# A change to a kernel

A Trainium2 kernel in raw Bass. Each change is traced through the code before it is run; then its result is given, and at the end why.

## The inputs

From the reference program:

~~~python
D_MODEL = 1024
BATCH = 1
SEQ = 256
DEPTH = 2
HEAD_DIM = 64
H_A = 8
KV_RANK = 128
H_IDX = 8
D_IDX = 64
TOPK_MAX = 256
H_B = 8
Q_BLOCK = 128
N_BUCKETS = 32
T5_MAX_DIST = 128
G_C = 8
CHUNK = 128
C_WIDTH = G_C * HEAD_DIM
G_D = 8
D_WIDTH = G_D * HEAD_DIM
CONV_W = 3
D_FF = 2816
N_EVEN = (DEPTH + 1) // 2
N_ODD = DEPTH // 2
ALPHA = (2.0 * DEPTH) ** 0.25
BETA = (8.0 * DEPTH) ** -0.25
LN_EPS = 1e-5
EVEN_WIDTHS = (H_A * HEAD_DIM, KV_RANK, H_IDX * D_IDX, D_IDX, H_IDX,
               H_B * HEAD_DIM, H_B * HEAD_DIM, H_B * HEAD_DIM, H_B)
ODD_WIDTHS = (C_WIDTH, C_WIDTH, D_WIDTH, D_WIDTH, D_WIDTH)
EVEN_PROJ = sum(EVEN_WIDTHS)
ODD_PROJ = sum(ODD_WIDTHS)
EVEN_MIX = H_A * HEAD_DIM + H_B * HEAD_DIM
ODD_MIX = C_WIDTH + D_WIDTH
F32 = jnp.float32
N_MIXERS = 4
GRID_W = 64
MEM_LEN = 256
NORM_EPS = 1e-6
ATT_HEADS = 16
ATT_KV_HEADS = 4
ATT_HEAD_DIM = D_MODEL // ATT_HEADS
ATT_Q_W = ATT_HEADS * ATT_HEAD_DIM
ATT_KV_W = ATT_KV_HEADS * ATT_HEAD_DIM
WINDOW = 128
def setup_inputs(seed=0):
    out = dict(first_inputs(seed))
    for name, value in second_inputs(seed + 1).items():
        if name != "x":
            out[name + "_2"] = value
    return out
def setup_inputs(seed=0):
    import zlib
    import numpy as np
    out = dict(_drawn_inputs(seed))
    spreads = {}
    factors = {'od_sgu_g': 25.086,
     'a_sink_2': 8.0,
     'b_lb_logits_2': 8.0,
     'ffn_conv_b_2': 3.322,
     'od_sgu_b': 2.695}
    for name, (base, spread) in spreads.items():
        noise = np.random.default_rng([zlib.crc32(name.encode()), seed]).standard_normal(out[name].shape)
        drawn = base * np.exp(spread * noise) if base else spread * noise
        out[name] = jnp.asarray(drawn.astype(out[name].dtype))
    for name, factor in factors.items():
        out[name] = (out[name] * factor).astype(out[name].dtype)
    return out
~~~

## The kernel

This version passes the check below. Parts that the changes do not touch are left out, as marked.

~~~python
from contextlib import ExitStack
import numpy as np
import concourse.bass as bass
from concourse import mybir
F32 = mybir.dt.float32
F32R = mybir.dt.float32r
BF16 = mybir.dt.bfloat16
I32 = mybir.dt.int32
ALU = mybir.AluOpType
ACT = mybir.ActivationFunctionType
AX = mybir.AxisListType
ALPHA = 4.0 ** 0.25
# ... lines 13 to 26 left out
        up, down = ("up1", "down1") if kind == 1 else ("up2", "down2")
# ... lines 28 to 69 left out
SCHED, FIRST, FILL = schedule()
NTILE = len(SCHED)
SPLIT = [m for m in range(NTILE) if SCHED[m][0][:3] != "mem"]
PLACE = {m: i for i, m in enumerate(SPLIT)}
DONE = [0] * NTILE
# ... lines 75 to 77 left out
    DONE[_m] = _n
for _m in range(NTILE - 2, -1, -1):
    if SCHED[_m][3] == 0:
        DONE[_m] = DONE[_m + 1]
# ... lines 82 to 85 left out
LAST = [FIRST["ev_o"] + 3, ffn_down(0, 10), FIRST["od_o"] + 3, ffn_down(1, 10),
# ... lines 87 to 94 left out
NEXT = [l + len(f) + 1 for l, f in zip(LAST, FILL)]
MS0 = {"even": 0, 0: 8, "odd": 30, 1: 38, "window": 60, 2: 72, "hgrn": 94, 3: 106}
CC = {}
# ... lines 98 to 103 left out
PC = {}
# ... lines 105 to 112 left out
        self.sem, self.n = sem, 0
    def up(self):
        self.n += 1
        return self.sem
# ... lines 117 to 130 left out
def program(nc, T, out):
    with ExitStack() as ctx:
        pe, ve, ac, po, sp = nc.tensor, nc.vector, nc.scalar, nc.gpsimd, nc.sync
# ... lines 134 to 142 left out
        XS = sb("XS", [128, 8, 512], F32R)
        MS = sb("MS", [128, 12, 512], F32R)
# ... lines 145 to 155 left out
        bank = [ctx.enter_context(nc.psum_tensor(f"ps{i}", [128, 512], F32)) for i in range(8)]
        accs = [[bank[0], bank[1]], [bank[2], bank[3]]]
# ... lines 158 to 161 left out
        MEM = ar[:, ARENA - 2048:ARENA].rearrange("p (k t) -> p k t", k=8)
        MK = [ar[:, a:a + 1024] for a in (8240, 10306)]
        MV = [ar[:, a + 1024:a + 2048] for a in (8240, 10306)]
        def C(name, rows=128):
            a, b = CC[name]
            return cc[0:rows, a:b]
# ... lines 168 to 180 left out
        w_hi, w_lo_p, w_lo_v, w_done = sem("w_hi"), sem("w_lo_p"), sem("w_lo_v"), sem("w_done")
        dv, aa, pp = mark("dv"), mark("aa"), mark("pp")
# ... lines 183 to 191 left out
        ms_hi, ms_lo = mark("ms_hi"), mark("ms_lo")
# ... lines 193 to 214 left out
        def high_part(m):
            if m in PLACE:
                p, w = PLACE[m], SCHED[m][2]
                if m == 0:
                    ac.wait_ge(d_w0, 16)
                    ac.activation(whi[0][:, 0:1024], raw[0][:, 0:1024], ACT.Copy).then_inc(w_hi0)
                    landed(ac, 0)
                    ac.activation(whi[0][:, 1024:2048], raw[0][:, 1024:2048], ACT.Copy).then_inc(w_hi)
                    return
                landed(ac, m)
                if p >= NSPLIT:
                    ac.wait_ge(w_done, DONE[SPLIT[p - NSPLIT]])
                ac.activation(parts_of(m)[0][:, 0:w], raw[m % NRAW][:, 0:w], ACT.Copy).then_inc(w_hi)
# ... lines 228 to 235 left out
        def low_part_dve(m):
            if m in PLACE and (not POOLT[m] or SHARED[m]):
                r, (hi, lo), w = raw[m % NRAW], parts_of(m), SCHED[m][2]
                if m == 0:
                    a, b = slice(0, 1024), slice(1024, 2048)
                    ve.wait_ge(w_hi0, 1)
                    ve.tensor_tensor(lo[:, a], r[:, a], hi[:, a].bitcast(F32), ALU.subtract).then_inc(w_lo0)
                    ve.wait_ge(w_hi, 1)
                    ve.tensor_tensor(lo[:, b], r[:, b], hi[:, b].bitcast(F32), ALU.subtract).then_inc(w_lo_v)
# ... lines 245 to 247 left out
                ve.tensor_tensor(lo[:, c], r[:, c], hi[:, c].bitcast(F32), ALU.subtract).then_inc(w_lo_v)
        ahead = {"act": 0, "pool": 0, "dve": 0, "sp": 0}
        def act_weights(m):
            while ahead["act"] <= min(m, NTILE - 1):
                high_part(ahead["act"])
                ahead["act"] += 1
# ... lines 254 to 257 left out
        def dve_weights(m):
            while ahead["dve"] <= min(m, NTILE - 1):
                low_part_dve(ahead["dve"])
                ahead["dve"] += 1
# ... lines 262 to 265 left out
        def weights(m):
            if POOLT[m]:
                pe.wait_ge(w_lo_p, LOP[m])
            if not POOLT[m] or SHARED[m]:
                pe.wait_ge(w_lo_v, LOV[m])
            return parts_of(m)
        def project(m, o, ready=None, blocks=(0, 1)):
            S = XS
            if m == 0:
                pe.wait_ge(w_lo0, 1)
                hi, lo = parts_of(0)
            else:
                hi, lo = weights(m)
            for i in blocks[:SCHED[m][2] // 1024]:
                d = o[:, 256 * i:256 * i + 256]
                if m == 0 and i == 1:
                    weights(0)
                for k in range(8):
                    if ready and i == 0:
                        ready(k)
                    c = slice(1024 * i + 128 * k, 1024 * i + 128 * k + 128)
                    pe.matmul(d, hi[:, c], S[:, k, 0:256], start=(k == 0), stop=False)
                    pe.matmul(d, hi[:, c], S[:, k, 256:512], start=False, stop=False)
                    last = pe.matmul(d, lo[:, c], S[:, k, 0:256], start=False, stop=(k == 7))
            if blocks[-1] == 1:
                last.then_inc(w_done)
        def accumulate(tiles, S, ks, n, accs, ready, first, last):
            per = 2048 // n
            c = min(n, 512)
            times = SCHED[tiles[-1]][3]
            got = [(i,) + parts_of(m) for i, m in enumerate(tiles)]
            seen = -1
            whole = list(range((n + 511) // 512))
            for tt in range(2):
                if times < 4:
                    parts = [(got, whole)]
                elif tt == 0:
                    parts = [(got[:-1], whole), (got[-1:], [0]), (got[-1:], [1])]
                else:
                    parts = [(got, [0]), (got, [1])]
                for some, hs in parts:
                    for i, hi, lo in some:
                        if i > seen:
                            weights(tiles[i])
                            seen = i
                        for j in range(per):
                            k = ks[i * per + j]
                            ready(k, tt)
                            sh = S[:, k, 128 * tt:128 * tt + 128]
                            sl = S[:, k, 256 + 128 * tt:384 + 128 * tt]
                            begin = first and i == 0 and j == 0
                            end = last and i == len(got) - 1 and j == per - 1
                            for p, (x, w) in enumerate(((sh, hi), (sh, lo), (sl, hi))):
                                for h in hs:
                                    ins = pe.matmul(accs[tt][h][:, 0:c], x, w[:, n * j + c * h:n * j + c * h + c],
                                                    start=(begin and p == 0), stop=(end and p == 2))
                    if times == 4 and len(hs) == 1:
                        ins.then_inc(w_done)
                if times == 2 or (times == 1 and tt == 1):
                    ins.then_inc(w_done)
        def output(m0, K, ready):
            n = K // 2
            for i in range(n - 2):
                accumulate([m0 + i], MS, [2 * i, 2 * i + 1], 1024, accs, ready, i == 0, False)
            accumulate([m0 + n - 2, m0 + n - 1], MS, list(range(K - 4, K)), 1024, accs, ready, False, True)
        def ms_ready(base, place=lambda k: k):
            return lambda k, tt: pe.wait_ge(ms_lo.sem, base + place(k) + 1)
        def xs_both(n):
            def ready(k):
                if k % 4 == 0:
                    pe.wait_ge(xs0.sem, 2 * n + k // 4 + 1)
                    pe.wait_ge(xs1.sem, 2 * n + k // 4 + 1)
            return ready
        def xs_half(n):
            return lambda k, tt: pe.wait_ge((xs1 if tt else xs0).sem, 2 * n + (2 if tt else k // 4 + 1))
        def no_wait(k, tt=0):
            return None
        def ms_high(chunk, src):
            ac.activation(MS[:, chunk, 0:256], src, ACT.Copy).then_inc(ms_hi.up())
        def ms_low(chunk, src):
            ve.wait_ge(ms_hi.sem, ms_lo.n + 1)
            ve.tensor_tensor(MS[:, chunk, 256:512], src, MS[:, chunk, 0:256].bitcast(F32),
                             ALU.subtract).then_inc(ms_lo.up())
        def root_dve(dst, src, scale, eps):
            ve.wait_ge(dv.sem, dv.n)
            ve.tensor_scalar(dst, src, scale, eps, ALU.mult, ALU.add).then_inc(nv.up())
# ... lines 352 to 356 left out
        def newton(dst, src, scale, eps, between=lambda: None):
            n = src.shape[1]
            a, b, y = nw[:, 0:n], nw[:, 16:16 + n], dst
            ve.tensor_scalar(a, src, scale, eps, ALU.mult, ALU.add).then_inc(dv.up())
# ... lines 361 to 386 left out
        def norm_pe(n):
# ... lines 388 to 390 left out
            for tt in range(2):
                for f, i, j in CUTS[n][tt]:
                    fill_pe(n, f, i, j)
                for q in range(2):
# ... lines 395 to 399 left out
                    for i in range(4):
                        k = 4 * q + i
                        last = pe.transpose(o[:, 128 * i:128 * i + 128], rows[:, tt, 128 * k:128 * k + 128], ident)
                    last.then_inc(tp.up())
# ... lines 404 to 407 left out
        def fill_pe(n, f, first, end):
# ... lines 409 to 415 left out
            for x in range(first, end):
                if name == "mem_k":
                    b, k = x // 8, x % 8
                    last = pe.matmul(key_bank(n)[:, 256 * b:256 * b + 256], w[:, 1024 * b + 128 * k:1024 * b + 128 * k + 128],
                                     MEM[:, k, :], start=(k == 0), stop=(k == 7))
                else:
                    tt, k = x // 4, x % 4
                    alone = n != 5
                    last = pe.matmul(bank[6 + tt][:, :], MEM[:, 4 * (i % 2) + k, 128 * tt:128 * tt + 128],
                                     w[:, 512 * k:512 * k + 512], start=(k == 0 and (alone or f == 0)),
                                     stop=(k == 3 and (alone or f == 1)))
            if end == (16 if name == "mem_k" else 8):
                last.then_inc(w_done)
        def fill_act(n):
            for f, m in enumerate(FILL[n]):
                name, i = SCHED[m][0], SCHED[m][1]
                if name == "mem_k":
                    ac.wait_ge(w_done, DONE[m])
                    ac.activation(MK[i // 2][:, 512 * (i % 2):512 * (i % 2) + 512], key_bank(n)[:, :], ACT.Copy).then_inc(f_out.up())
                elif i in (0, 3):
                    ac.wait_ge(w_done, DONE[m])
                    for tt in range(2):
                        ac.activation(MV[i // 2][:, 512 * tt:512 * tt + 512], bank[6 + tt][:, :], ACT.Copy).then_inc(f_out.up())
        def fill_dve(n):
            if n == 3:
                ve.wait_ge(w_done, DONE[FILL[n][0]])
# ... lines 442 to 452 left out
        def xs_act(n, tt):
            for q in range(2):
                hi, lo, bv = xs_views(tt, q)
                ac.wait_ge(tp.sem, 4 * n + 2 * tt + q + 1)
                ac.activation(hi, bv, ACT.Copy).then_inc(xh.up())
        def xs_dve(n, tt):
            for q in range(2):
                hi, lo, bv = xs_views(tt, q)
                ve.wait_ge(xh.sem, 4 * n + 2 * tt + q + 1)
                ve.tensor_tensor(lo, bv, hi.bitcast(F32), ALU.subtract).then_inc((xs1 if tt else xs0).up())
        def layer_norm_dve(n, tt):
            o = 32 * tt
            for h in range(2):
                c = half_rows(h)
                ve.wait_ge(w_done, acc_done(n, tt, h))
# ... lines 468 to 503 left out
        def residual_dve(n, tt):
            def gained(h):
                c = half_rows(h)
                ve.tensor_tensor(yb[:, tt, c], accs[tt][h][:, :], gb[:, 0, c], ALU.mult).then_inc(dv.up())
# ... lines 508 to 550 left out
        def norm_act(n):
# ... lines 552 to 555 left out
            if n == 0:
                ac.wait_ge(g_tp.sem, 1)
                ac.activation(gp[0:32, 0:128], bank[7][0:32, 0:128], ACT.Copy).then_inc(g_cp.up())
# ... lines 559 to 615 left out
        def mem_pe():
            pe.wait_ge(b_out.sem, 8)
            for q in range(4):
                for tt in range(2):
                    pe.wait_ge(m_rw.sem, tt + 1)
                    for i in range(2):
                        k = 2 * q + i
                        last = pe.transpose(bank[q][:, 256 * i + 128 * tt:256 * i + 128 * tt + 128],
                                            gb[:, tt, 128 * k:128 * k + 128], ident)
                last.then_inc(m_tp.up())
        def prelude_pe():
            pe.wait_ge(d_id, 16)
            for tt in range(2):
                pe.wait_ge(d_x[tt], 16)
                for q in range(2):
                    o = bank[x_bank[tt][q]]
                    for i in range(4):
                        k = 4 * q + i
                        last = pe.transpose(o[:, 128 * i:128 * i + 128], xn[:, tt, 128 * k:128 * k + 128], ident)
                    last.then_inc(x_tp.up())
# ... lines 636 to 638 left out
        def prelude_act():
            for tt in range(2):
                for q in range(2):
                    hi, lo, bv = x_views(tt, q)
                    ac.wait_ge(x_tp.sem, 2 * tt + q + 1)
                    ac.activation(hi, bv, ACT.Copy).then_inc(x_hi.up())
            act_weights(1)
        def mem_act():
            ac.wait_ge(d_pc, 16)
            for k in range(8):
                ac.wait_ge(m_tp.sem, k // 2 + 1)
                ac.activation(MEM[:, k, :], bank[k // 2][:, 256 * (k % 2):256 * (k % 2) + 256], ACT.Copy,
                              scale=col("memg", k)).then_inc(m_ev.up())
# ... lines 652 to 655 left out
        def prelude_dve():
            ve.memset(mhalf, -0.5).then_inc(half.up())
            for tt in range(2):
                for q in range(2):
                    hi, lo, bv = x_views(tt, q)
                    ve.wait_ge(x_hi.sem, 2 * tt + q + 1)
                    ve.tensor_tensor(lo, bv, hi.bitcast(F32), ALU.subtract).then_inc(x_lo.up())
# ... lines 663 to 687 left out
        def top_pe(h, base, s, score):
            if h >= 2:
                pe.wait_ge(a_ex.sem, base + h - 1)
            score(s[h % 2]).then_inc(a_sc.up())
        def turn_pe(h, base, t, P, pairs):
            pe.wait_ge(a_nm.sem, base + h + 1)
            if h >= 2:
                pe.wait_ge(a_pt[h % 2].sem, (base + h) // 2)
            p = P[h % len(P)]
            for a, b in pairs:
                last = pe.transpose(t[h % 2][:, b:b + 128], p[:, a:a + 128], ident)
            last.then_inc(a_tn.up())
        def turned_pe(h, base):
            pe.wait_ge(a_pt[h % 2].sem, (base + h) // 2 + 1)
        def top_dve(h, base, s, NM, segs, sink=None):
            nm = NM[h % 4]
            ve.wait_ge(a_sc.sem, base + h + 1)
# ... lines 705 to 715 left out
        def soft_act(h, base, s, P, NM, segs, sink=None):
            nm, p = NM[h % 4], P[h % len(P)]
            ac.wait_ge(a_mx.sem, base + h + 1)
            if h >= len(P):
                ac.wait_ge(a_tn.sem, base + h - len(P) + 1)
# ... lines 721 to 725 left out
        def normal_dve(h, base, P, NM, segs, sink=None):
            nm, p = NM[h % 4], P[h % len(P)]
            ve.wait_ge(a_ex.sem, base + h + 1)
# ... lines 729 to 736 left out
        def copy_act(h, base, t, PT, n):
            if h % 2 == 0:
                ac.wait_ge(a_tn.sem, base + h + 1)
                if h >= 2:
                    ac.wait_ge(a_va.sem, base + h - 1)
                ac.activation(PT[0][:, 0:n], t[0][:, 0:n], ACT.Copy).then_inc(a_pt[0].up())
        def copy_dve(h, base, t, PT, n):
            if h % 2:
                ve.wait_ge(a_tn.sem, base + h + 1)
                if h >= 2:
                    ve.wait_ge(a_va.sem, base + h - 1)
                ve.tensor_copy(PT[1][:, 0:n], t[1][:, 0:n]).then_inc(a_pt[1].up())
        R = Arena(ar)
# ... lines 750 to 757 left out
        S = R(384)
# ... lines 759 to 761 left out
        MB = R(192).bitcast(BF16)
# ... lines 763 to 781 left out
        def even_pe():
# ... lines 783 to 816 left out
            accumulate([ev_], XS, [0, 1, 2, 3], 512, acc, no_wait, True, False)
            accumulate([ev_ + 1], XS, [4, 5, 6, 7], 512, acc, no_wait, False, True)
# ... lines 819 to 853 left out
        def score_b(o, h):
            c = 256 * h
            pe.wait_ge(e_ac.sem, max(AT_QB[h // 2], AT_KB[h // 2]))
            for tt in range(2):
                a, b = esegs[tt]
                pe.matmul(o[:, a:b], QX[:, c + 128 * tt:c + 128 * tt + 128], KX[:, c:c + b - a], start=True, stop=False)
                last = pe.matmul(o[:, b - 128:b], identb, cmb, start=False, stop=True)
            return last
        def pair_free(p):
            if p == 0:
                pe.wait_ge(e_ac.sem, 16)
            if p >= 2:
                pe.wait_ge(ms_lo.sem, E0 + p - 1)
# ... lines 867 to 885 left out
        def score_a(o, h):
# ... lines 887 to 891 left out
            for tt in range(2):
# ... lines 893 to 895 left out
                last = pe.matmul(o[:, a:b], identb, MB[:, a:b], start=False, stop=True)
# ... lines 897 to 914 left out
        def even_act():
            def out_of(m, i, dst, scale=1.0):
                ac.wait_ge(w_done, DONE[m])
                b = bank[4 + [0, 1, 2, 0, 1, 2, 3, 0, 0, 0, 3, 3][m - ea]]
                ac.activation(dst, b[:, 256 * i:256 * i + 256], ACT.Copy, scale=scale).then_inc(e_ac.up())
            def heads_of(m, i, dst, c, scale=1.0):
                ac.wait_ge(w_done, DONE[m])
                b = bank[4 + [0, 1, 2, 0, 1, 2, 3, 0, 0, 0, 3, 3][m - ea]]
                for r in range(2):
                    p = slice(64 * r, 64 * r + 64)
                    ins = ac.activation(dst[p, 512 * c + 256 * r:512 * c + 256 * r + 256], b[p, 256 * i:256 * i + 256], ACT.Copy,
                                        scale=scale)
# ... lines 927 to 933 left out
            for j in range(2):
# ... lines 935 to 937 left out
                ac.wait_ge(w_done, DONE[ea + 1 + j])
                ac.activation(QI[:, 512 * j:512 * j + 512], bank[5 + j][:, :], ACT.Copy, scale=0.125).then_inc(e_ac.up())
# ... lines 940 to 951 left out
            ac.activation(FW[z, :], FW[z, :], ACT.Exp, scale=-1.0).then_inc(aa.up())
# ... lines 953 to 962 left out
            for tt in range(2):
                ac.wait_ge(w_done, DONE[ev_ + 1] - 1 + tt)
                ac.activation(VB[:, 512 * tt:512 * tt + 512], bank[tt][:, :], ACT.Copy).then_inc(e_ac.up())
# ... lines 966 to 968 left out
            for i in range(-2, 22):
# ... lines 970 to 981 left out
                if i == 1:
                    ac.wait_ge(w_done, DONE[eb + 1])
                    ac.activation(QA[:, 256:768], bank[7][:, :], ACT.Copy).then_inc(e_ac.up())
# ... lines 985 to 988 left out
                if 0 <= i - 6 < 8:
# ... lines 990 to 993 left out
                    ac.activation(QL[h % 3], bank[7][:, 0:256], ACT.Copy, scale=0.125).then_inc(e_ql.up())
# ... lines 995 to 998 left out
        def even_dve():
# ... lines 1000 to 1018 left out
            ve.tensor_tensor(S[:, 0:128], S[:, 0:128], C("cmf"), ALU.add).then_inc(dv.up())
            ve.tensor_tensor(S[:, 256:384], S[:, 256:384], C("cmf"), ALU.add).then_inc(dv.up())
# ... lines 1021 to 1039 left out
            ve.tensor_tensor_scan(FW[z, :], C("ones", 104), FZ[z, :], 0.0, ALU.mult, ALU.add).then_inc(dv.up())
# ... lines 1041 to 1097 left out
        R = Arena(ar)
# ... lines 1099 to 1122 left out
        def ffn_act(k):
            act_weights(ffn_up(k, 1) + 1)
            for j in range(22):
# ... lines 1126 to 1128 left out
                ac.wait_ge(w_done, DONE[t])
# ... lines 1130 to 1135 left out
                else:
                    ac.activation(g[:, 0:256], o[:, 0:256], ACT.Identity, scale=w[1],
# ... lines 1138 to 1145 left out
            act_weights(NEXT[2 * k + 1])
        def ffn_dve(k):
            dve_weights(ffn_up(k, 1) + 1)
            for j in range(22):
# ... lines 1150 to 1173 left out
                dve_weights(t + 3)
                ms_low(j % 6, h)
                if j % 2 and 0 < j // 2 < 9:
                    dve_weights(t + 4)
            dve_weights(NEXT[2 * k + 1] - (k == 1))
        def ffn_pool(k):
            pool_weights(NEXT[2 * k + 1])
        def ffn_sp(k):
# ... lines 1182 to 1185 left out
            sp_weights(NEXT[2 * k + 1])
        R = Arena(ar)
        VG, XC = R(1024), R(1024)
        GN, SW = R(512), R(1024)
        MSR = MS[:, :, :].rearrange("p c t -> p (c t)")
        XH, XL, WH, WL = MSR[:, 4096:5120], MSR[:, 5120:6144], MSR[:, 2048:3072], MSR[:, 3072:4096]
# ... lines 1192 to 1202 left out
        M0 = MS0["odd"]
        def odd_pe():
            accumulate([ov], XS, [0, 1, 2, 3], 512, [[bank[0]], [bank[1]]], xs_half(1), True, False)
            accumulate([ov + 1], XS, [4, 5, 6, 7], 512, [[bank[0]], [bank[1]]], xs_half(1), False, True)
            project(ot, bank[4])
            project(ot + 1, bank[5])
            filled(1)
            project(ot + 2, bank[6])
            project(ot + 3, bank[7])
            pe.wait_ge(o_u.sem, 1)
            project(ot + 4, bank[4])
            pe.wait_ge(o_u.sem, 2)
            project(ot + 5, bank[5])
            pe.wait_ge(o_wl.sem, 2)
            pe.wait_ge(d_sb, 16)
            for c in range(4):
                o = bank[[6, 7, 4, 5][c]]
                pe.wait_ge(o_z.sem, c + 1)
                pe.matmul(o[:, :].rearrange("p (t n) -> p t n", t=2), C("ones", 1)[:, 0:128],
                          SB[:, 256 * c:256 * c + 256].unsqueeze(1).to_broadcast([1, 2, 256]), start=True, stop=False)
                w = slice(256 * c, 256 * c + 256)
                for tt in range(2):
# ... lines 1225 to 1228 left out
                    last = pe.matmul(d, XH[:, x], WL[:, w], start=False, stop=(tt == 1))
                last.then_inc(o_mx.up())
            for j in range(2):
                pe.wait_ge(o_x.sem, j + 1)
                project(ot + 6 + j, bank[6 + j])
            output(oo, 8, ms_ready(M0))
        def odd_act():
            act_weights(ov + 3)
            for tt in range(2):
                ac.wait_ge(w_done, DONE[ov + 1] - 1 + tt)
                ac.activation(VG[:, 512 * tt:512 * tt + 512], bank[tt][:, :], ACT.Gelu_apprx_tanh).then_inc(o_vg.up())
            for j in range(2):
                act_weights(ot + j + 2)
                ac.wait_ge(w_done, DONE[ot + j])
# ... lines 1243 to 1246 left out
            ac.activation(WH, SW, ACT.Copy).then_inc(o_wh.up())
            for i in range(4):
                act_weights(ot + i + 4)
                if i == 1:
                    ac.wait_ge(o_vn.sem, 1)
                    ac.activation(XH, XC, ACT.Copy).then_inc(o_xh.up())
                ac.wait_ge(w_done, DONE[ot + 2 + i])
                if i >= 2:
                    ac.wait_ge(o_z.sem, i - 1)
                ac.activation(GC[i % 2], bank[[6, 7, 4, 5][i]][:, 0:256], ACT.Copy).then_inc(o_gc.up())
# ... lines 1257 to 1266 left out
            act_weights(NEXT[2])
        def odd_dve():
            ve.wait_ge(d_sw, 16)
            ve.tensor_tensor(SW.rearrange("p (g t) -> p g t", g=8), SW.rearrange("p (g t) -> p g t", g=8),
                             C("tril").unsqueeze(1).to_broadcast([128, 8, 128]), ALU.mult).then_inc(o_sw.up())
# ... lines 1272 to 1274 left out
            dve_weights(ot)
# ... lines 1276 to 1278 left out
            ve.tensor_reduce(S1, v3, AX.X, ALU.add).then_inc(dv.up())
# ... lines 1280 to 1283 left out
            dve_weights(ot + 3)
            ve.wait_ge(o_sx.sem, 1)
            ve.tensor_reduce(S2, x3, AX.X, ALU.add).then_inc(dv.up())
# ... lines 1287 to 1293 left out
            dve_weights(ot + 4)
            ve.wait_ge(o_wh.sem, 1)
            ve.tensor_tensor(WL, SW, WH.bitcast(F32), ALU.subtract).then_inc(o_wl.up())
            for i in range(4):
                if i < 3:
                    dve_weights(ot + 5 + i)
# ... lines 1300 to 1312 left out
            dve_weights(oo)
# ... lines 1314 to 1324 left out
            for j in range(2):
                ve.wait_ge(w_done, DONE[ot + 6 + j])
# ... lines 1327 to 1331 left out
            dve_weights(NEXT[2])
        def odd_pool():
            pool_weights(NEXT[2])
        def odd_sp():
            sp.wait_ge(ms_lo.sem, MS0["odd"])
# ... lines 1337 to 1339 left out
            sp.wait_ge(xr.sem, xr_at(1, 1, 1))
            sp.dma_start(SB, bass.AP(tensor=T["od_sgu_b"].tensor, offset=0, ap=[[0, 1], [1, 1024]])).then_inc(d_sb, 16)
            sp_weights(oo + 1)
            gains_sp(2)
        class Cross:
            def __init__(self, m0, layer, base, ms1, pbank, vbank, s, t, P, PT, NM):
                a = (10818, 12354)[layer]
                self.MK, self.MV, self.XQ = MK[layer], MV[layer], ar[:, a:a + 1024]
                self.m0, self.layer, self.base, self.ms1 = m0, layer, base, ms1
                self.pbank, self.vbank, self.s, self.t = pbank, vbank, s, t
                self.P, self.PT, self.NM = P, PT, NM
                self.xq, self.va = mark(f"c_xq{layer}"), mark(f"c_va{layer}")
        csegs = [(0, 256), (256, 512)]
        cpairs = [(0, 0), (128, 256), (256, 128), (384, 384)]
        def cross_score(X, o, h):
            pe.wait_ge(X.xq.sem, h // 2 + 1)
            for tt in range(2):
                c = 256 * h + 128 * tt
                last = pe.matmul(o[:, 256 * tt:256 * tt + 256], X.XQ[:, c:c + 128], X.MK[:, 256 * h:256 * h + 256],
                                 start=True, stop=True)
            return last
        def cross_value(X, h, at):
            if h >= 2:
                pe.wait_ge(ms_lo.sem, X.ms1 + h - 1)
            for s in range(2):
                last = pe.matmul(X.vbank[h % 2][:, 0:256], X.MV[:, 512 * s + 128 * h:512 * s + 128 * h + 128],
                                 X.PT[at % 2][:, 256 * s:256 * s + 256], start=(s == 0), stop=(s == 1))
            last.then_inc(a_va.up())
        def cross_query_act(X, j):
            ac.wait_ge(w_done, DONE[X.m0 + j])
            ac.activation(X.XQ[:, 512 * j:512 * j + 512], X.pbank[j][:, :], ACT.Copy,
                          scale=float(np.float32(128 ** -0.5))).then_inc(X.xq.up())
        R = Arena(ar)
        KR, QR, VN = R(512), R(2048), R(512)
        wQ = [R(512) for _ in range(2)]
        wT = [R(512) for _ in range(2)]
        wP = [R(512) for _ in range(4)]
# ... lines 1377 to 1385 stand in the diff
        r_qh, r_qs = mark("r_qh"), mark("r_qs")
        r_ns, r_in, r_rot, r_out, r_vn = mark("r_ns"), mark("r_in"), mark("r_rot"), mark("r_out"), mark("r_vn")
        WB, W0 = 16, MS0["window"]
# ... lines 1389 to 1412 stand in the diff
                    turned_pe(i - 4, WB)
                    window_values(i - 5)
                if 16 <= i - 4 < 20:
                    turned_pe(i - 4, WB)
# ... lines 1417 to 1437 stand in the diff
            for tt in range(2):
                t = slice(128 * tt, 128 * tt + 128)
                pe.matmul(o[:, 256 * tt:256 * tt + 256], QS[:, c, r, t], KD[:, c // 4, r, :], start=(tt == 0), stop=False)
                pe.matmul(o[:, 256 * tt:256 * tt + 256], QS[:, c, r, t], KL[:, c // 4, r, :], start=False, stop=False)
            for tt in range(2):
                d = o[:, 128:256] if tt == 0 else o[:, 256:384]
                last = pe.matmul(d, identb, cmb if tt == 0 else cmb2, start=False, stop=(tt == 1))
            return last
        def window_values(i):
            c = i // 2
# ... lines 1448 to 1455 stand in the diff
                    last = pe.matmul(o[64 * r:64 * r + 64, 0:256], VN[:, 256 * s + 64 * kvh:256 * s + 64 * kvh + 64],
                                     wPT[r][:, 256 * s:256 * s + 256], start=(s == 0), stop=(s == 1))
                    if s == 1:
                        last.then_inc(a_va.up())
        def sink_of(i):
            if i >= 16:
                return None
            h = whead(i)[2]
            return col("sink", h), NS[:, h:h + 1]
        def rope_in_act(i):
# ... lines 1466 to 1479 stand in the diff
        def head_rows(r):
            return slice(64 * r, 64 * r + 64)
        def split_act(i):
            ac.wait_ge(r_out.sem, i + 1)
            for r in range(2):
                if i == 0:
                    src = KR[head_rows(r), :].rearrange("p (j t) -> p j t", j=2)
                    ac.activation(KD[head_rows(1 - r), :, r, :], src, ACT.Copy)
                    ins = ac.activation(KD[head_rows(r), :, r, :], src, ACT.Copy)
                else:
                    src = QR[head_rows(r), 512 * i - 512:512 * i].rearrange("p (c t) -> p c t", c=2)
                    ins = ac.activation(QS[head_rows(r), 2 * i - 2:2 * i, r, :], src, ACT.Copy)
            ins.then_inc(r_qh.up())
        def split_dve(i):
            ve.wait_ge(r_qh.sem, i + 1)
            for r in range(2):
                if i == 0:
                    src = KR[head_rows(r), :].rearrange("p (j t) -> p j t", j=2)
                    ve.memset(KL[head_rows(1 - r), :, r, :].bitcast(F32), 0.0)
                    ins = ve.tensor_tensor(KL[head_rows(r), :, r, :], src, KD[head_rows(r), :, r, :].bitcast(F32), ALU.subtract)
                else:
                    src = QR[head_rows(r), 512 * i - 512:512 * i].rearrange("p (c t) -> p c t", c=2)
                    ins = ve.tensor_tensor(QS[head_rows(1 - r), 2 * i - 2:2 * i, r, :], src,
                                           QS[head_rows(r), 2 * i - 2:2 * i, r, :].bitcast(F32), ALU.subtract)
            ins.then_inc(r_qs.up())
# ... lines 1505 to 1510 stand in the diff
            act_weights(wp)
            rope_in_act(1)
            ac.wait_ge(r_ns.sem, 1)
            split_act(0)
# ... lines 1515 to 1546 stand in the diff
        def window_dve():
            a, b = PC["sink"]
            ve.tensor_scalar(NS, pc[:, a:b], -1.0, None, ALU.mult).then_inc(r_ns.up())
            dve_weights(wv)
            rope_dve(0)
            dve_weights(wp)
            split_dve(0)
            rope_dve(1)
            dve_weights(wp + 1)
            split_dve(1)
            dve_weights(wp + 2)
            for i in range(-2, 26):
                if 0 <= i < 20:
                    top_dve(i, WB, wS, wNM, csegs, sink_of(i))
                if 0 <= i - 2 < 20:
                    normal_dve(i - 2, WB, wP, wNM, csegs, sink_of(i - 2))
                if 0 <= i - 3 < 20:
                    copy_dve(i - 3, WB, wTB, wPT, 512)
                if 0 <= i - 4 < 16 and i % 2:
                    p = (i - 4) // 2
                    ms_low(p, wV[p % 2][:, 0:256])
# ... lines 1568 to 1579 stand in the diff
        def window_sp():
            sp_weights(wo + 3)
            gains_sp(4)
            next_gain_sp(4)
        R = Arena(ar)
        HV = yb
        SZ, SQ = R(512), R(512)
        SN = [R(512) for _ in range(2)]
        LF = R(514)
        QQ = [R(256) for _ in range(2)]
        GT = [R(256) for _ in range(2)]
        FL, FE = R(512), R(512)
        X1_, X2_, X3_ = R(256), R(512), R(512)
        HS = [R(512) for _ in range(2)]
        UD = R(64)
        SR, RS = R(256), R(256)
        UG = [R(256) for _ in range(2)]
        ON = [R(256) for _ in range(2)]
        AA, EG, MM = R(48), R(48), R(16)
# ... lines 1599 to 1606 left out
        MAIN, DIAG, HVAL, HSUM = bank[4], bank[5], bank[6], bank[7]
        hv, hx, hw, ht, ho = (FIRST["hg_" + k] for k in "vxwto")
        HB, H0 = 36, MS0["hgrn"]
        xS, xT = [bank[6], bank[7]], [bank[4], bank[5]]
        X1 = Cross(hx, 1, 36, H0, xT, xT, xS, xT, hP, hPT, hNM)
# ... lines 1612 to 1622 left out
        def hgrn_pe():
            accumulate([hv], XS, [0, 1], 1024, accs, xs_half(6 - 1), True, False)
            filled(5)
            project(hx, bank[4], xs_both(6 - 1))
            project(hx + 1, bank[5])
            accumulate([hw], XS, [2, 3], 1024, accs, no_wait, False, False)
            for i in range(2):
                top_pe(i, HB, xS, lambda o, i=i: cross_score(X1, o, i))
            accumulate([hw + 1], XS, [4, 5], 1024, accs, no_wait, False, False)
            pe.wait_ge(X1.xq.sem, 2)
# ... lines 1633 to 1636 left out
            accumulate([hw + 2], XS, [6, 7], 1024, accs, no_wait, False, True)
            for i in range(2):
                turned_pe(i, HB)
                cross_value(X1, i, i)
            for n in range(10):
                if n < 8:
# ... lines 1643 to 1646 left out
                    project(at_z(n), BZ[n % 2])
                elif n == 8:
                    accumulate([ho], MS, [8, 9], 1024, accs, rows_free, True, False)
                else:
                    accumulate([ho + 2], MS, [0, 1], 1024, accs, head_done, False, False)
                if n == 0:
                    for i in range(2, 4):
                        pe.wait_ge(ms_lo.sem, H0 + i - 1)
# ... lines 1655 to 1657 left out
                if n < 8:
# ... lines 1659 to 1662 left out
                    project(at_q(n), BQ[n % 2])
                elif n == 8:
                    accumulate([ho + 1], MS, [10, 11], 1024, accs, head_done, False, False)
                else:
                    accumulate([ho + 3], MS, [2, 3], 1024, accs, head_done, False, False)
                if n == 0:
                    for i in range(2, 4):
                        turned_pe(i, HB)
# ... lines 1671 to 1675 left out
            accumulate([ho + 4, ho + 5], MS, [4, 5, 6, 7], 1024, accs, head_done, False, True)
        def head_done(k, tt):
            pe.wait_ge(ms_lo.sem, H0 + (k - 8 if k >= 8 else k + 4) + 1)
# ... lines 1679 to 1681 left out
        def scores_pe(h):
# ... lines 1683 to 1685 left out
            else:
                pe.wait_ge(ms_lo.sem, H0 + 4)
# ... lines 1688 to 1700 left out
            for half_, X in ((64, X2_), (128, X3_)):
                for o in range(0, 256, 2 * half_):
                    L_, R_ = slice(o, o + half_), slice(o + half_, o + 2 * half_)
                    for x, ks, qs in ((X[:, 0:256], L_, R_), (X[:, 256:512], R_, L_)):
                        tile, r = ks.start // 128, ks.start % 128
                        last = pe.matmul(MAIN[r:r + half_, 256 * tile + qs.start:256 * tile + qs.stop], x[:, ks], x[:, qs],
                                         start=True, stop=True)
            last.then_inc(h_sc.up())
        def values_pe(h):
# ... lines 1710 to 1713 left out
            for sb_ in range(2):
                last = pe.matmul(HVAL[:, 0:256], HV[:, sb_, 128 * h:128 * h + 128], HS[h % 2][:, 256 * sb_:256 * sb_ + 256],
                                 start=(sb_ == 0), stop=(sb_ == 1))
            last.then_inc(h_va.up())
        def squares_pe(h):
# ... lines 1719 to 1721 left out
            pe.matmul(HSUM[:, 0:256], C("ones")[:, 0:128], SR, start=True, stop=True).then_inc(h_su.up())
        def hgrn_act():
# ... lines 1724 to 1727 left out
            cross_query_act(X1, 0)
            act_weights(hw + 1)
            cross_query_act(X1, 1)
# ... lines 1731 to 1738 left out
            for tt in range(2):
                for h in range(2):
                    ac.wait_ge(w_done, DONE[hw + 2] - 1 + tt)
                    ac.activation(HV[:, tt, 512 * h:512 * h + 512], accs[tt][h][:, :], ACT.Copy).then_inc(h_vn.up())
# ... lines 1743 to 1745 left out
            for n in range(11):
                if 0 <= n - 1 < 8:
# ... lines 1748 to 1752 left out
                    for d in range(2):
                        o = 8 * d + h
                        ins = ac.activation(lf[:, d, 1:257], SZ[:, 256 * d:256 * d + 256], ACT.Ln, bias=lm[:, o:o + 1],
                                            scale=e0[:, o:o + 1])
# ... lines 1757 to 1759 left out
                if 0 <= n - 1 < 8:
# ... lines 1761 to 1764 left out
                    ac.activation(NN, DD, ACT.Exp, scale=-1.0).then_inc(h_de.up())
# ... lines 1766 to 1768 left out
                if n < 8:
                    ac.wait_ge(w_done, DONE[at_z(n)])
# ... lines 1771 to 1775 left out
                    ac.activation(SN[n % 2], BZ[n % 2][:, :], ACT.Sigmoid, scale=-1.0).then_inc(h_sz.up())
# ... lines 1777 to 1788 left out
                if n < 8:
                    ac.wait_ge(w_done, DONE[at_q(n)])
# ... lines 1791 to 1796 left out
            act_weights(NEXT[6])
        def root_act(h):
# ... lines 1799 to 1801 left out
            ac.activation(RS, HSUM[:, 0:256], ACT.Ln, bias=EPS, scale=1.0 / 128).then_inc(aa.up())
            ac.wait_ge(aa.sem, aa.n)
            ac.activation(RS, RS, ACT.Exp, scale=-0.5).then_inc(h_rs.up())
# ... lines 1805 to 1885 left out
        def differences_dve(h):
# ... lines 1887 to 1890 left out
            ve.tensor_reduce(steps[:, :, 1:8], lf[:, :, 17:241].rearrange("p d (j n) -> p d j n", n=32), AX.X, ALU.add).then_inc(dv.up())
# ... lines 1892 to 1907 left out
        def masked_dve(h):
# ... lines 1909 to 1912 left out
            ve.tensor_tensor(s, MAIN[:, :], C("m1"), ALU.mult).then_inc(dv.up())
            ve.tensor_tensor(UD, DIAG[:, 0:64], C("mbc"), ALU.mult).then_inc(h_mk.up())
# ... lines 1915 to 1945 left out
        def hgrn_pool():
            pool_weights(at_q(1))
            for n in range(1, 8):
                if n < 3:
                    po.wait_ge(h_fa.sem, n)
                else:
                    po.wait_ge(ms_lo.sem, H0 + 4 + n - 2)
# ... lines 1953 to 2049 left out
def constants():
# ... lines 2051 to 2053 left out
    def put(name, a):
        lo, hi = CC[name]
# ... lines 2056 to 2064 left out
    for tile in range(2):
        for s in range(128):
            b = s // 32
            lo = 128 * tile + 32 * b
# ... lines 2069 to 2075 left out
    put("sin", np.tile(np.sin(ang), (4, 1)))
    rot = np.zeros((128, 128))
# ... lines 2078 to 2091 left out
def layouts(d):
# ... lines 2093 to 2101 left out
    def span(lo, n=1):
# ... lines 2103 to 2111 left out
    wx = np.concatenate([w, fw], axis=1)
# ... lines 2113 to 2155 left out
    def put(name, v):
        lo, hi = PC[name]
# ... lines 2158 to 2187 left out
~~~

## The check

Each version is built for the chip and then run in the instruction-level simulator with its race detector on. The run must end, and the outputs must be finite and agree with the reference within bounds. A version can fail by a data race, a semaphore race, a deadlock, NaN or inf, wrong values, a read of memory that it has not written, or a refusal by the build. The simulator fills memory that was never written with NaN and refuses most reads of bytes that still belong to an earlier tile.

## Change 1, to the kernel above

~~~diff
--- before.py
+++ after.py
@@ -1377,9 +1377,10 @@
         wPT = [R(512) for _ in range(2)]
         wNM = [R(8) for _ in range(4)]
         NS = R(16)
-        wS, wTB, wV = [bank[0], bank[1]], [bank[2], bank[3]], [bank[4], bank[5]]
+        wS, wTB, wV = [bank[4], bank[5]], [bank[6], bank[6]], [bank[7][:, 0:256], bank[7][:, 256:512]]
+        wIN = [bank[1], bank[0], bank[1], bank[0], bank[1]]
         wk, wv, wq, wp, wx, wo = (FIRST["wa_" + k] for k in "kvqpxo")
-        X0 = Cross(wx, 0, 16 + 16, MS0["window"] + 8, [bank[6], bank[7]], wV, wS, wTB, wP, wPT, wNM)
+        X0 = Cross(wx, 0, 16 + 16, MS0["window"] + 8, [bank[0], bank[3]], wV, wS, wTB, wP, wPT, wNM)
         QS = MS[:, 0:8, :].rearrange("p c (r t) -> p c r t", r=2)
         KD = MS[:, 8:10, :].rearrange("p c (r t) -> p c r t", r=2)
         KL = MS[:, 10:12, :].rearrange("p c (r t) -> p c r t", r=2)
@@ -1389,24 +1390,27 @@
         def whead(i):
             c, r = i // 2, i % 2
             return c, r, (c % 4) + 4 * r + 8 * (c // 4)
-        def rotate_pe(i, o):
+        def rotate_pe(i):
             pe.wait_ge(r_in.sem, i + 1)
-            pe.matmul(o[:, :], C("rot"), wQ[i % 2], start=True, stop=True).then_inc(r_rot.up())
+            if i:
+                pe.wait_ge(r_out.sem, i)
+            pe.matmul(bank[2][:, :], C("rot"), wQ[i % 2], start=True, stop=True).then_inc(r_rot.up())
         def window_pe():
-            project(wk, bank[4], xs_both(3))
+            project(wk, wIN[0], xs_both(3))
             filled(3)
-            project(wq, bank[6])
-            rotate_pe(0, bank[7])
-            accumulate([wv], XS, list(range(8)), 256, [[bank[0]], [bank[1]]], no_wait, True, True)
-            pe.wait_ge(r_out.sem, 1)
-            rotate_pe(1, bank[7])
-            project(wp, bank[5])
+            project(wq, wIN[1])
+            rotate_pe(0)
+            accumulate([wv], XS, list(range(8)), 256, [[bank[3][:, 0:256]], [bank[3][:, 256:512]]], no_wait, True, True)
+            rotate_pe(1)
+            project(wp, wIN[2])
             for i in range(-2, 26):
                 if 0 <= i < 20:
                     if i == 0:
                         pe.wait_ge(r_vn.sem, 2)
                     top_pe(i, WB, wS, lambda o, i=i: window_score(o, i) if i < 16 else cross_score(X0, o, i - 16))
                 if 0 <= i - 3 < 20:
+                    if i > 3:
+                        turned_pe(i - 4, WB)
                     turn_pe(i - 3, WB, wTB, wP, cpairs)
                 if 0 <= i - 4 < 16 and i % 2:
                     turned_pe(i - 5, WB)
@@ -1417,21 +1421,37 @@
                     cross_value(X0, i - 20, i - 4)
                 if i in (0, 1):
                     pe.wait_ge(r_in.sem, 2)
-                    project(wp + 1, bank[6], blocks=(i,))
-                if i in (5, 6):
+                    project(wp + 1, wIN[3], blocks=(i,))
+                if i in (2, 3):
+                    pe.wait_ge(r_in.sem, 3)
+                    project(wp + 2, wIN[4], blocks=(i - 2,))
+                if i in (4, 5):
                     pe.wait_ge(r_in.sem, 4)
-                    project(wp + 2, bank[6], blocks=(i - 5,))
-                if i in (8, 9):
-                    pe.wait_ge(r_in.sem, 5)
-                    project(wx, bank[6], blocks=(i - 8,))
-                if i in (11, 12):
-                    pe.wait_ge(r_out.sem, 5)
-                    project(wx + 1, bank[7], blocks=(i - 11,))
-                if i in (1, 3, 7):
-                    j = {1: 2, 3: 3, 7: 4}[i]
-                    pe.wait_ge(r_out.sem, j)
-                    rotate_pe(j, bank[7])
-            output(wo, 12, ms_ready(W0))
+                    project(wx, bank[0], blocks=(i - 4,))
+                if i in (6, 7):
+                    project(wx + 1, bank[3], blocks=(i - 6,))
+                if i in (0, 4, 7):
+                    rotate_pe({0: 2, 4: 3, 7: 4}[i])
+                if i in wOUT:
+                    k = wOUT.index(i)
+                    if k == 0:
+                        pe.wait_ge(X0.xq.sem, 2)
+                        pe.wait_ge(r_out.sem, 5)
+                    output_block(wo + k // 2, k % 2, k, W0)
+            accumulate([wo + 4, wo + 5], MS, [8, 9, 10, 11], 1024, accs, ms_ready(W0), False, True)
+        wOUT = [9, 10, 12, 13, 15, 17, 19, 21]
+        def output_block(m, j, k, base):
+            hi, lo = weights(m)
+            pe.wait_ge(ms_lo.sem, base + k + 1)
+            for tt in range(2):
+                sh = MS[:, k, 128 * tt:128 * tt + 128]
+                sl = MS[:, k, 256 + 128 * tt:384 + 128 * tt]
+                for p, (x, w) in enumerate(((sh, hi), (sh, lo), (sl, hi))):
+                    for h in range(2):
+                        last = pe.matmul(accs[tt][h][:, 0:512], x, w[:, 1024 * j + 512 * h:1024 * j + 512 * h + 512],
+                                         start=(k == 0 and p == 0), stop=False)
+            if j == 1:
+                last.then_inc(w_done)
         def window_score(o, i):
             c, r, h = whead(i)
             pe.wait_ge(r_qs.sem, 2 + c // 2)
@@ -1448,8 +1468,6 @@
             o = wV[c % 2]
             if c >= 2:
                 pe.wait_ge(ms_lo.sem, W0 + c - 1)
-            elif c == 1:
-                pe.wait_ge(r_in.sem, 3)
             for s in range(2):
                 for r in range(2):
                     kvh = 2 * (c // 4) + r
@@ -1466,14 +1484,14 @@
             ac.wait_ge(w_done, DONE[[wk, wq, wp, wp + 1, wp + 2][i]])
             if i >= 2:
                 ac.wait_ge(r_out.sem, i - 1)
-            ac.activation(wQ[i % 2], bank[[4, 6, 5, 6, 6][i]][:, :], ACT.Copy, scale=0.125 if i else 1.0).then_inc(r_in.up())
+            ac.activation(wQ[i % 2], wIN[i][:, :], ACT.Copy, scale=0.125 if i else 1.0).then_inc(r_in.up())
         def rope_dve(i):
             v2 = lambda ap: ap.rearrange("p (a n) -> p a n", a=2)
             bc = lambda name: C(name).unsqueeze(1).to_broadcast([128, 2, 256])
             dst = KR if i == 0 else QR[:, 512 * i - 512:512 * i]
             q, x = wQ[i % 2], wT[i % 2]
             ve.wait_ge(r_rot.sem, i + 1)
-            ve.tensor_tensor(v2(x), v2(bank[7][:, :]), bc("sin"), ALU.mult).then_inc(dv.up())
+            ve.tensor_tensor(v2(x), v2(bank[2][:, :]), bc("sin"), ALU.mult).then_inc(dv.up())
             ve.tensor_tensor(v2(dst), v2(q), bc("cos"), ALU.mult).then_inc(dv.up())
             ve.wait_ge(dv.sem, dv.n)
             ve.tensor_tensor(dst, dst, x, ALU.add).then_inc(r_out.up())
@@ -1505,6 +1523,7 @@
         def pair_act(p, ms0, V, ready):
             ac.wait_ge(a_va.sem, ready)
             ms_high(p, V[p % 2][:, 0:256])
+        wHIGH = {0: wx, 3: wx + 1, 5: wo, 7: wo + 1, 10: wo + 2, 11: wo + 3, 14: wo + 4, 18: wo + 5, 22: NEXT[4]}
         def window_act():
             act_weights(wv)
             rope_in_act(0)
@@ -1515,32 +1534,25 @@
             act_weights(wp + 1)
             for tt in range(2):
                 ac.wait_ge(w_done, DONE[wv] - 1 + tt)
-                ac.activation(VN[:, 256 * tt:256 * tt + 256], bank[tt][:, 0:256], ACT.Copy).then_inc(r_vn.up())
+                ac.activation(VN[:, 256 * tt:256 * tt + 256], bank[3][:, 256 * tt:256 * tt + 256], ACT.Copy).then_inc(r_vn.up())
             split_act(1)
             act_weights(wp + 2)
             rope_in_act(2)
             for i in range(-2, 26):
-                if i in (3, 5, 9):
-                    split_act({3: 2, 5: 3, 9: 4}[i])
+                if i in (2, 6, 9):
+                    split_act({2: 2, 6: 3, 9: 4}[i])
                 if 0 <= i - 3 < 20:
                     copy_act(i - 3, WB, wTB, wPT, 512)
                 if 0 <= i - 4 < 16 and i % 2:
                     pair_act((i - 4) // 2, W0, wV, WB + i - 3)
                 if 16 <= i - 4 < 20:
                     pair_act(8 + i - 20, W0, wV, WB + i - 3)
-                if i == 0:
-                    act_weights(wx)
-                if i == 2:
-                    rope_in_act(3)
-                if i == 5:
-                    act_weights(wx + 1)
-                if i == 7:
-                    rope_in_act(4)
-                    act_weights(wo)
-                if i in (10, 13):
-                    j = (i - 10) // 3
-                    cross_query_act(X0, j)
-                    act_weights(wo + 1 + j)
+                if i in (2, 4):
+                    rope_in_act(2 + i // 2)
+                if i in (6, 8):
+                    cross_query_act(X0, i // 2 - 3)
+                if i in wHIGH:
+                    act_weights(wHIGH[i])
                 if 0 <= i < 20:
                     soft_act(i, WB, wS, wP, wNM, csegs, sink_of(i))
             act_weights(NEXT[4])
@@ -1568,12 +1580,12 @@
                 if 16 <= i - 4 < 20:
                     p = 8 + i - 20
                     ms_low(p, wV[p % 2][:, 0:256])
-                if i in (0, 5):
-                    dve_weights(wx + (i == 5))
-                if i in (1, 3, 7):
-                    rope_dve({1: 2, 3: 3, 7: 4}[i])
-                if i in (3, 5, 9):
-                    split_dve({3: 2, 5: 3, 9: 4}[i])
+                if i in (1, 3):
+                    dve_weights(wx + i // 2)
+                if i in (0, 4, 7):
+                    rope_dve({0: 2, 4: 3, 7: 4}[i])
+                if i in (2, 6, 9):
+                    split_dve({2: 2, 6: 3, 9: 4}[i])
             dve_weights(NEXT[4])
         def window_pool():
             pool_weights(NEXT[4])
~~~

### Trace

1. Hunks in order.
   - Setup: `wS` moves to banks 4/5, `wTB` to bank 6 twice, `wV` to the two halves of bank 7. `wIN` alternates banks 1/0, and X0's `pbank` becomes banks 0/3.
   - `rotate_pe` always writes bank 2 and waits `r_out` itself.
   - `window_pe`: wv goes to the two halves of bank 3. Projections and rotations get new slots, an extra `turned_pe(i - 4)` precedes each turn, and `output_block` runs inside the loop at `wOUT`.
   - `window_values` drops the `r_in` 3 wait.
   - `rope_in_act` and `rope_dve` read the new banks.
   - `window_act` gains `wHIGH`, reads VN from bank 3, and moves the split, rope and query slots. `window_dve` moves likewise.

2. Input banks. wk goes to bank 1. wq goes to bank 0. `rotate_pe(0)` waits `r_in` 1, so wp into bank 1 follows the read of wk. wp+1 into bank 0 waits `r_in` 2, wp+2 into bank 1 waits `r_in` 3, and wx into bank 0 waits `r_in` 4. wx+1 into bank 3 follows the `r_vn` 2 wait at i=0. Each overwrite follows its reader, so these close.

3. Rotations. `rotate_pe(i)` waits `r_out` at i, the read of bank 2 by rope i-1. Rotation 2 is at i=0, after `rope_in_act(2)`, which precedes the ACT loop. Rotation 3 at i=4 needs `rope_in_act(3)`, at ACT i=2, which needs wp+1, finished at PE i=1. Rotation 4 at i=7 needs ACT i=4 and wp+2 from PE i=3. The splits at 2, 6 and 9 follow ropes at 0, 4 and 7. Scores need split 2 at head 4, split 3 at head 8 and split 4 at head 12. No cycle here.

4. Does the output accumulation in banks 0-3 meet live data? At i=9 it waits `X0.xq` 2 (bank 0 and bank 3 read by the queries, ACT i=6 and 8) and `r_out` 5 (bank 2 read, which also implies `r_in` 5 for bank 1). Blocks k=0..7 at 9, 10, 12, 13, 15, 17, 19, 21 need pairs 0..7, made at i=5, 7, 9, 11, 13, 15, 17, 19. Each pair is earlier. `start` is true only for k=0, p=0 in each of four banks. Nothing else writes those banks before the final accumulate, which has `first=False`. It closes.

5. Weight pacing. `wHIGH` asks for wo+3 at i=11 and wo+4 at i=14. With a ring of three, these need wo done at PE i=10 and wo+1 at i=13, which fits. `NSPLIT`, `POOLT` and the raw waits are left out, so whether a wo low part belongs to DVE, which now runs `dve_weights(NEXT[4])` only after the loop, cannot be settled from the printed lines.

6. Bank 6 shared by both turns. At i=4, `turned_pe(0)` waits `a_pt[0]` at 9, the copy of head 0, before head 1's transposes. At i=11, `turned_pe(7)` precedes turn 8. At i=22, `turned_pe(18)` precedes turn 19. The copies sit one iteration earlier on ACT or DVE. Ordered, whole bank at a time.

7. Bank 7 shared by two value halves. The Trainium skill's PSUM page says two engines touching one bank and quadrant collide even at disjoint columns. Is pair c's write ordered after the reads of pair c-1, in the other half? Middle trip c=3, PE i=11: `turned_pe(7)` needs `copy_dve(7)` at DVE i=10. DVE's queue has `ms_low(2)` at i=9 ahead of it, and `ms_low(2)` waits for `ms_hi` of pair 2. VectorE is a strict FIFO by the skill's PSUM page, so the waited increment of `copy_dve(7)` covers `ms_low(2)` too. So window pairs are ordered across halves by the odd head's copy. That part closes. The dropped `r_in` 3 wait guarded bank 5 against wp, which no longer goes there.

8. The cross heads take one head per value, so the same argument must be redone. At PE i=20, `cross_value(X0, 0, 16)` writes half 0. The same-half reader, pair 6, is closed by `output_block` k=6 at i=19, which waits W0+7. Pair 7 in half 1 was written at i=19. Its readers are ACT i=19, after `copy_act(16)`, and DVE i=19, after `normal_dve(17)`. The PE waits at i=20 are head 15's `a_pt` counter, `turned_pe(16)` and `a_nm` for head 17. All of those are met before pair 7's reads, so none covers them.

9. Next trip, i=21: `cross_value(X0, 1, 17)` writes half 1. `if h >= 2` skips its `ms_lo` wait. `turned_pe(17)` waits `copy_dve(17)`, at DVE i=20 and ahead of `ms_low(8)`. `turn_pe(18)` waits `normal_dve(18)`, also ahead. `output_block` k=7 comes later in the same iteration. So after `cross_value(0)`, PE issues four transposes and then writes bank 7, while ACT's `ms_high(8)` and then DVE's `ms_low(8)` read bank 7 half 0 on the same partitions. No wait stands between. The window is short, and there is no output block at i=20 to spread it.

10. At i=22, h=2 waits `ms_lo` at ms1+1, cross pair 8. Pair 9's reads of half 1 remain unordered against the write to half 0. The old code gave the two values banks 4 and 5, where neither access could meet.

11. Bank 3 for wv. `accumulate` finishes tt=0 in columns 0:256, increments `w_done`, and goes on with tt=1 in columns 256:512 of the same bank. ACT waits `DONE[wv] - 1 + tt`, so for tt=0 it waits only for the first increment, then reads `bank[3][:, 0:256]`. PE is then free to be writing tt=1, 24 matmuls on all 128 partitions. No wait orders that read against those writes. The earlier version used banks 0 and 1 for exactly these two. Values survive by bytes, and the tt=1 `start` clears bits only of a finished group, so the hazard is the bank collision itself.

12. Weighing. Ropes, splits, the moved output and bank 6 hold on the printed waits. What stays open is engine overlap within a bank: ACT's VN read against PE in bank 3, met first, and the cross values in bank 7 afterwards. Disjoint columns do not excuse it by the chip's rule. The forecast is a PSUM bank conflict. Two doubts remain: whether the checker judges by bank or by bytes, and the unseen tile ownership of step 5.

Verdict before the run: it fails with a data race (chance of passing: 36 in 100).

### Result

The version failed with a data race.

~~~text
PsumBankConflict: PSUM bank conflict (core 0): Activation READ(ps3) and the earlier PE WRITE(ps3) both use PSUM bank 3, partitions 0-31, and nothing orders them: the earlier instruction is PE instruction #4301 and engine Activation is only synchronized with PE instructions through #4282.
Prior Instruction I-4825 :  PE Matmult out=[dt.float32@ps3_set+256:[[512, 128], [1, 256]]] in=[dt.float32r@whi2_set+1536:[[2048, 128], [1, 256]], dt.float32r@XS_set+3200:[[4096, 128], [1, 128]]] start_tensor_calc=False stop_tensor_calc=False tile_size=(128, 128) tile_position=(0, 0) 
Current Instruction I-11079 : ACT Activation wait:S[s_w_done]>=114 out=[dt.float32@ar_set+2560:[[14270, 128], [1, 256]]] in=[dt.float32@ps3_set:[[512, 128], [1, 256]], 0, 1, 0] func=ActivationFunctionType.Copy  update:S[s_r_vn]++1
~~~

## Trying a fix

Step 11 found this: `s_w_done>=114` is `DONE[wv] - 1`, ordering ACT only through PE #4282, while #4301, with output `ps3_set+256`, is k=6 of tt=1. Both reads must wait for `DONE[wv]`. Steps 8 to 10 name the matching bank 7 hazard, also closed.

~~~diff
--- before.py
+++ after.py
@@ -1419,4 +1419,5 @@
                 if 16 <= i - 4 < 20:
                     turned_pe(i - 4, WB)
+                    pe.wait_ge(ms_lo.sem, W0 + i - 12)
                     cross_value(X0, i - 20, i - 4)
                 if i in (0, 1):
@@ -1534,5 +1535,5 @@
             act_weights(wp + 1)
             for tt in range(2):
-                ac.wait_ge(w_done, DONE[wv] - 1 + tt)
+                ac.wait_ge(w_done, DONE[wv])
                 ac.activation(VN[:, 256 * tt:256 * tt + 256], bank[3][:, 256 * tt:256 * tt + 256], ACT.Copy).then_inc(r_vn.up())
             split_act(1)
~~~

ACT's first VN read now follows the last write into bank 3. At i=20 to 23 the new counts are W0+8 to W0+11, the low parts of pairs 7 to 10, each made one iteration earlier, so no cycle appears. Pair 7's split follows `window_values` at i=19. The main risk is hidden: a `wo` low part owned by DVE would deadlock at PE i=9, because `dve_weights(NEXT[4])` comes after the loop. Chance of passing: 76 in 100.

The patched version passed the check.

The pass confirms that no conflict remains in bank 3 and that no wait deadlocks. It does not prove the bank 7 wait, which no run tested alone; the patched version was not run on a chip. The patch cures the fault and gives up the overlap of the first `VN` read with tt=1. The forecast's deadlock rested on left-out lines and did not occur. The window pairs need no mending, by step 7.

## Why change 1 failed

The deciding rule is on the Trainium skill's PSUM page: TensorE writing and ScalarE reading one bank and quadrant at the same time collide even at disjoint columns, and the colliding read mostly returns wrong data. When they overlap on a chip, the page says it raises an error there too (not run). Before the change the same wait was safe, because the two halves stood in `bank[0]` and `bank[1]`.

The trace in hindsight. Step 11 decided it: same lines, same bank, same pair of engines as the message. Step 1 is loose on one point: `if i > 3` leaves the first turn, at i=3, without the extra `turned_pe`.

Recounted, and they hold: 24 matmuls per tt; `a_pt[0]` at 9; pairs at i=5 to 19 against blocks at i=9 to 21; rope and split slots.

The result settles the step 12 doubt: the check goes by bank, since the two accesses named touch different columns. Step 5 rested on left-out lines and on an assumed ring of three; the patched version leaves those lines as they were and passed, so that doubt closes for the check.

The second fault, steps 8 to 10, was likely real, but no message showed it. The patched version does not have it: before each `cross_value` of X0, PE waits for `W0 + i - 12`, which counts the low part of every earlier pair and so follows the reads of the other half of bank 7.

To carry over. When two results that had separate PSUM banks are packed into halves of one bank, recheck every wait that lets one engine read or write one half while a different engine may read or write the other on the same 32-partition quadrant. Disjoint columns do not separate them.
